# A change to a kernel

A Trainium2 kernel in Tile for eight cores. Each change is traced through the code before it is run; then its result is given, and at the end why.

## The inputs

From the reference program:

~~~python
D_MODEL = 1024
BATCH = 1
SEQ = 1024
DEPTH = 1
D_MIX = D_MODEL
D_FOX = D_MIX // 2
D_RET = D_MIX - D_FOX
FOX_HEADS = 8
FOX_HEAD_DIM = D_FOX // FOX_HEADS
RET_HEADS = 4
RET_HEAD_DIM = D_RET // RET_HEADS
D_FF = 2816
BLOCK_Q = 128
RET_CHUNK = 128
ROPE_BASE = 10000.0
LN_EPS = 1e-5
N_MOD = 9
DEEPNORM_ALPHA = (2.0 * DEPTH) ** 0.25
DEEPNORM_BETA = (8.0 * DEPTH) ** -0.25
FFN_RES_WEIGHT = 0.5
SPLITS = [D_FOX, 2 * D_FOX, 3 * D_FOX, 3 * D_FOX + FOX_HEADS,
          3 * D_FOX + FOX_HEADS + D_RET, 3 * D_FOX + FOX_HEADS + 2 * D_RET,
          3 * D_FOX + FOX_HEADS + 3 * D_RET]
D_IN_PROJ = 3 * D_FOX + FOX_HEADS + 4 * D_RET
kernel_name = "fox_retnet_hymba_macaron_deepnorm_adaln"
_first_inputs = setup_float32
_narrow_inputs = setup_float32
~~~

The reference program's inputs, by name, type and shape, before any split over the cores:

~~~text
x: bfloat16 [1, 1024, 1024]
c: bfloat16 [1, 1024]
w_ada: bfloat16 [1, 1024, 9216]
b_ada: bfloat16 [1, 9216]
ffn1_w_gate: bfloat16 [1, 1024, 2816]
ffn1_w_up: bfloat16 [1, 1024, 2816]
ffn1_w_down: bfloat16 [1, 2816, 1024]
ln1_g: bfloat16 [1, 1024]
ln1_b: bfloat16 [1, 1024]
w_in: bfloat16 [1, 1024, 3592]
fox_b_f: bfloat16 [1, 8]
ret_gn_g: bfloat16 [1, 512]
ret_gn_b: bfloat16 [1, 512]
w_o: bfloat16 [1, 1024, 1024]
ln2_g: bfloat16 [1, 1024]
ln2_b: bfloat16 [1, 1024]
ffn2_w_gate: bfloat16 [1, 1024, 2816]
ffn2_w_up: bfloat16 [1, 1024, 2816]
ffn2_w_down: bfloat16 [1, 2816, 1024]
ln3_g: bfloat16 [1, 1024]
ln3_b: bfloat16 [1, 1024]
~~~

## The kernel

This version passes the check below.

~~~python
from contextlib import ExitStack
import numpy as np
import ml_dtypes
from concourse import bass, mybir
from concourse.libnrt import (
    PhysicalAddress,
    get_dma_mask_from_physical,
    logical_to_physical_core_id,
)
BF = mybir.dt.bfloat16
F32 = mybir.dt.float32
ALU = mybir.AluOpType
ACTF = mybir.ActivationFunctionType
AX = mybir.AxisListType
POOL = mybir.EngineType.Pool
D = 1024
P = 128
KT = 8
FF = 1408
MT = 11
HD = 64
EPS = 1e-5
ALPHA = 2.0 ** 0.25
NEG = -1e30
FCH = [(0, 256), (256, 384), (640, 384), (1024, 384)]
PE, ACT, DVE, SP = (
    mybir.EngineType.PE,
    mybir.EngineType.Activation,
    mybir.EngineType.DVE,
    mybir.EngineType.SP,
)
PKW = 652
TABW = 288
def input_shard_spec():
    ax = ("core_a", "core_b", "hbm")
    return {
        "c": (None, ax),
        "w_ada": (None, ax, None),
        "ffn1_w_gate": (None, None, "hbm"),
        "ffn1_w_up": (None, None, "hbm"),
        "ffn1_w_down": (None, "hbm", None),
        "ffn2_w_gate": (None, None, "hbm"),
        "ffn2_w_up": (None, None, "hbm"),
        "ffn2_w_down": (None, "hbm", None),
        "ret_gn_g": (None, "hbm"),
        "ret_gn_b": (None, "hbm"),
    }
def const_table():
    i = np.arange(P)
    ident = np.eye(P)
    trineg = np.where(i[None, :] <= i[:, None], 0.0, NEG)
    tri = (i[:, None] <= i[None, :]).astype(np.float64)
    sel = (i[:, None] % 32 == np.arange(4)[None, :]).astype(np.float64)
    t = np.concatenate([ident, tri, trineg, sel], axis=1)
    return t.astype(ml_dtypes.bfloat16)
def core_table():
    out = np.zeros((8, P, TABW), np.float32)
    inv = (10000.0 ** (-np.arange(64, dtype=np.float32) / 64)).astype(np.float32)
    for r in range(8):
        g, h = r // 2, r % 2
        t = out[r]
        for b, ch in enumerate((g, 7 - g)):
            pos = (ch * P + np.arange(P)).astype(np.float32)
            ang = (pos[:, None] * inv[None, :]).astype(np.float32).astype(np.float64)
            t[:, b * 128 : b * 128 + 64] = np.cos(ang)
            t[:, b * 128 + 64 : b * 128 + 128] = np.sin(ang)
            i = ch * P + np.arange(P, dtype=np.float64) - 512.0
            for hh in range(2):
                gam = 1.0 - 2.0 ** (-5.0 - (2 * h + hh))
                t[:, 256 + 2 * b + hh] = gam ** (-i) * 128 ** -0.5
                t[:, 260 + 2 * b + hh] = gam**i
                t[:, 264 + 2 * b + hh] = 0.5 * gam ** (2 * i)
            n, o = ((3, 0), (7, 3))[b]
            for c in range(n):
                t[:, 268 + o + c] = 1.0 if c < ch else 0.0
                t[:, 278 + o + c] = 0.0 if c < ch else NEG
    return out
def phys_of_rank(arm, rank):
    base = arm.logical - arm.logical % 8
    return logical_to_physical_core_id(base + rank, arm.node_id_4, trn_type="TRN2")
def take(mask, taken, n):
    free = [e for e in range(16) if (mask >> e) & 1 and not (taken >> e) & 1]
    assert len(free) >= n, (mask, taken, n)
    return sum(1 << e for e in free[:n])
def fan_out(cc, me, dests, per):
    pinned = {}
    taken = 0
    order = sorted(dests, key=lambda d: bin(get_dma_mask_from_physical(me, d[0])).count("1"))
    for d in order:
        m = take(get_dma_mask_from_physical(me, d[0]), taken, per)
        taken |= m
        pinned[d[0]] = m
    return pinned
def pair_send(tc, cc, out, in_, sem):
    for arm in tc.SwitchCoreId([POOL], n=128):
        me = arm.pa.phys
        p = PhysicalAddress.from_phys(me ^ 1)
        mask = get_dma_mask_from_physical(me, me ^ 1) & 0xFFFF
        cc.remote_dma_fused(
            [
                bass.RemoteDMATransfer(
                    dma_engine_mask=mask,
                    src=in_,
                    dst=bass.Dst(out, rid=p.rid, pnc=p.pnc, write_sem=sem.sem),
                )
            ]
        )
def group_send(tc, cc, in_, sem, ranks_of, slot_of, per):
    for arm in tc.SwitchCoreId([POOL], n=256):
        me = arm.pa.phys
        rank = arm.logical % 8
        out = slot_of(rank)
        dests = [(phys_of_rank(arm, r), out, in_) for r in ranks_of(rank)]
        masks = fan_out(cc, me, dests, per)
        tr = []
        for ph, o, i_ in dests:
            pa = PhysicalAddress.from_phys(ph)
            tr.append(
                bass.RemoteDMATransfer(
                    dma_engine_mask=masks[ph],
                    src=i_,
                    dst=bass.Dst(o, rid=pa.rid, pnc=pa.pnc, write_sem=sem.sem),
                )
            )
        cc.remote_dma_fused(tr)
def kernel(tc, ins, outs):
    nc = tc.nc
    out = outs[0]
    pid = nc.partition_id()
    g = pid // 2
    hp = pid % 2
    cst_d = nc.inline_tensor(const_table(), name="cst_tab")
    tab_d = nc.inline_tensor(core_table(), name="core_tab")
    def after(later, earlier):
        tc.add_manual_dep(
            later.ins,
            earlier.ins.name,
            mybir.DependencyInfo(mybir.DependencyClass.Sync, mybir.DependencyReason.DATA),
            reason="paced load",
        )
    with ExitStack() as es:
        sb = es.enter_context(tc.sbuf_pool(name="sb", bufs=1))
        wp = es.enter_context(tc.sbuf_pool(name="wp", bufs=1))
        rp = es.enter_context(tc.sbuf_pool(name="rp", bufs=1))
        wk = es.enter_context(tc.sbuf_pool(name="wk", bufs=1))
        ps = es.enter_context(tc.psum_pool(name="ps", bufs=1))
        def mm(dt=F32, shape=None):
            return ps.tile(shape or [P, 512], dt, name="mmt", tag="mm", bufs=4)
        rm = [rp.tile([P, 8, n], F32, name=f"rm{n}") for n in (16, 24, 32)]
        rpr = [[rp.tile([P, D], BF, name=f"rpr{s}{b}") for b in range(2)] for s in range(2)]
        rpr.append(rpr[0])
        rpk = [rp.tile([P, 4, PKW], BF, name=f"rpk{b}") for b in range(2)]
        rst = [rp.tile([P, 4, 256], BF, name=f"rst{b}") for b in range(2)]
        finall = rp.tile([P, 8, D], BF, name="finall")
        adab = finall[:].rearrange("p a b -> p (a b)")
        shared = [t[:] for t in rm] + [t[:] for r in rpr[:2] for t in r] + [t[:] for t in rpk + rst] + [finall[:]]
        cc = es.enter_context(
            tc.collective(replica_groups=[list(range(8))], shared_outs=shared, sems=24)
        )
        sems = list(cc.sems)
        es.enter_context(tc.manual_schedule(engines={PE, ACT, DVE, SP, POOL}))
        def sem():
            return sems.pop(0)
        paced = []
        def wload(out_, in_, lag=2, first=None):
            i = nc.sync.dma_start(out=out_, in_=in_)
            if first is not None:
                after(i, first)
            elif len(paced) >= lag:
                after(i, paced[-lag])
            paced.append(i)
            return i
        cin = sb.tile([P, 1], BF, name="cin")
        nc.sync.dma_start(out=cin[:], in_=ins["c"][0, :].unsqueeze(1))
        ada = sb.tile([P, 2048], BF, name="ada", tag="ff")
        nc.sync.dma_start(out=ada[:], in_=ins["w_ada"][0, :, 0:2048])
        cst = sb.tile([P, 388], BF, name="cst")
        nc.scalar.dma_start(out=cst[:], in_=cst_d[:, :])
        ident = cst[:, 0:128]
        tri = cst[:, 128:256]
        trineg = cst[:, 256:384]
        vrow = sb.tile([104, P], BF, name="vrow")
        nc.scalar.dma_start(out=vrow[0:72, :], in_=ins["b_ada"][0, :].rearrange("(a b) -> a b", b=P))
        xr = [sb.tile([P, D], BF, name=f"xr{b}", tag=f"xa{b}") for b in range(2)]
        row = [g * 128, (7 - g) * 128]
        for b in range(2):
            nc.sync.dma_start(out=xr[b][:], in_=ins["x"][0, bass.ds(row[b], 128), :])
        cact = sb.tile([P, 1], BF, name="cact")
        nc.scalar.activation(cact[:], cin[:], ACTF.Silu)
        for j, n in enumerate(("ln1_g", "ln1_b", "ln2_g", "ln2_b")):
            nc.scalar.dma_start(
                out=vrow[72 + 8 * j : 80 + 8 * j, :], in_=ins[n][0, :].rearrange("(a b) -> a b", b=P)
            )
        tab = sb.tile([P, TABW], F32, name="tab")
        nc.scalar.dma_start(out=tab[:], in_=tab_d[bass.ds(pid, 1), :, :].squeeze(0))
        def gu_tile(i):
            return wp.tile([P, 2, KT, FCH[i][1]], BF, name=f"gu{i}", tag=f"gu{i}")
        def load_gu(tag, t, i, first=None, parts=(0, 1)):
            c0, cs = FCH[i]
            for j in parts:
                n = ("gate", "up")[j]
                src = ins[f"{tag}_w_{n}"][0, :, c0 : c0 + cs].rearrange("(k p) c -> p k c", p=P)
                wload(t[:, j, :, :], src, first=first if j == parts[0] else None)
        def lk(gu, j, k, m):
            c = m * P
            for (c0, cs), w in zip(FCH, gu):
                if c0 <= c < c0 + cs:
                    return w[:, j, k, c - c0 : c - c0 + P]
        def load_dn(tag):
            dw = []
            for n in range(2):
                d = wp.tile([P, MT, 512], BF, name=f"dw{n}", tag=f"dw{n}")
                src = ins[f"{tag}_w_down"][0, :, n * 512 : n * 512 + 512].rearrange("(m p) c -> p m c", p=P)
                for m0, m1 in ((0, 6), (6, 11)):
                    wload(d[:, m0:m1, :], src[:, m0:m1, :])
                dw.append(d)
            return dw
        brow = {}
        def load_brow(q):
            for n in ("g", "b"):
                t = sb.tile([P, D], BF, name=f"br{q}{n}", tag=f"br{q % 2}{n}")
                wload(t[:], ins[f"ln{q}_{n}"][0, :].partition_broadcast(P))
                brow[q, n] = t
        gu1 = [gu_tile(i) for i in range(4)]
        load_gu("ffn1", gu1[0], 0, parts=(0,))
        mod = sb.tile([P, 72], F32, name="mod")
        vcol = sb.tile([P, 104], F32, name="vcol")
        c0s = (0, 16, 40, 72)
        def ada_mm(q, src):
            n = c0s[q + 1] - c0s[q]
            p = mm()
            for j in range(n):
                nc.tensor.matmul(p[:, j : j + 1], src[:, j * P : (j + 1) * P], cact[:], start=True, stop=True)
            t = sb.tile([P, n], F32, name=f"adap{q}")
            cp = nc.vector.tensor_copy(t[:], p[:, 0:n])
            s = sem()
            group_send(tc, cc, t[:], s, lambda r: list(range(8)), lambda r: rm[q][:, r, :], 2)
            cc.wait_inc(s, 16, acquire=[rm[q][:]])
            return cp
        def ada_sum(q):
            c0, c1 = c0s[q], c0s[q + 1]
            nc.vector.tensor_reduce(mod[:, c0:c1], rm[q][:].rearrange("p r f -> p f r"), axis=AX.X, op=ALU.add)
            nc.vector.tensor_tensor(mod[:, c0:c1], mod[:, c0:c1], vcol[:, c0:c1], ALU.add)
        gb = {}
        AB = {}
        modb = sb.tile([P, 72], BF, name="modb")
        def gate_rows(q, c0, scale):
            t = sb.tile([P, D], BF, name=f"gb{q}")
            nc.vector.tensor_copy(modb[:, c0 : c0 + 8], mod[:, c0 : c0 + 8])
            for n in range(2):
                p = mm()
                for k in range(4):
                    col = c0 + n * 4 + k
                    nc.tensor.matmul(
                        p[:, k * P : (k + 1) * P],
                        modb[:, col : col + 1].to_broadcast([P, P]),
                        ident,
                        start=True,
                        stop=True,
                    )
                nc.scalar.mul(t[:, n * 512 : (n + 1) * 512], p[:], scale)
            gb[q] = t
        def ln_cols(q, sh, sc, lg):
            a = sb.tile([P, 8], F32, name=f"lnA{q}")
            b = sb.tile([P, 8], F32, name=f"lnB{q}")
            s_ = sb.tile([P, 8], F32, name=f"lnS{q}")
            nc.vector.tensor_scalar(s_[:], mod[:, sc : sc + 8], 1.0, None, ALU.add)
            nc.vector.tensor_tensor(a[:], s_[:], vcol[:, lg : lg + 8], ALU.mult)
            nc.vector.tensor_tensor(b[:], s_[:], vcol[:, lg + 8 : lg + 16], ALU.mult)
            nc.vector.tensor_tensor(b[:], b[:], mod[:, sh : sh + 8], ALU.add)
            AB[q] = (a, b)
        cp0 = ada_mm(0, ada)
        load_gu("ffn1", gu1[0], 0, first=cp0, parts=(1,))
        for i in range(1, 4):
            load_gu("ffn1", gu1[i], i)
        wload(adab[:, 0:3072], ins["w_ada"][0, :, 2048:5120])
        W1 = load_dn("ffn1")
        for c0 in (3072, 5120):
            wload(adab[:, c0 : c0 + 2048], ins["w_ada"][0, :, c0 + 2048 : c0 + 4096])
        load_brow(1)
        xT = sb.tile([P, KT, 256], BF, name="xT", tag="hx")
        for b in range(2):
            p = mm(BF, [P, KT, P])
            for k in range(KT):
                nc.tensor.transpose(p[:, k, :], xr[b][:, k * P : (k + 1) * P], ident)
            (nc.vector.tensor_copy if b == 0 else nc.scalar.copy)(xT[:, :, b * P : (b + 1) * P], p[:])
        vp = mm(BF, [P, 1024])
        nc.tensor.transpose(vp[:, 0:104], vrow[:], ident[0:104, 0:104])
        nc.scalar.copy(vcol[:], vp[:, 0:104])
        ada_sum(0)
        sc1 = sb.tile([P, 8], F32, name="sc1")
        nc.vector.tensor_scalar(sc1[:], mod[:, 8:16], 1.0, None, ALU.add)
        hT1 = sb.tile([P, KT, 256], BF, name="hT1", tag="hh")
        for k in range(KT):
            if k % 4 != 3:
                nc.vector.tensor_scalar(
                    hT1[:, k, :], xT[:, k, :], sc1[:, k : k + 1], mod[:, k : k + 1], ALU.mult, ALU.add
                )
            else:
                nc.scalar.activation(
                    hT1[:, k, :], xT[:, k, :], ACTF.Identity, bias=mod[:, k : k + 1], scale=sc1[:, k : k + 1]
                )
        diag = sb.tile([P, 10, P], BF, name="diag")
        m01 = sb.tile([P, 10], BF, name="m01")
        nc.gpsimd.memset(adab[:, 7168:8192], 0.0)
        nc.gpsimd.tensor_copy(m01[:], tab[:, 268:278])
        for c in range(10):
            nc.gpsimd.tensor_scalar(diag[:, c, :], ident, tab[:, 268 + c : 269 + c], None, ALU.mult)
        lfx = []
        for b in range(2):
            t = sb.tile([P, 2, 4, 32], BF, name=f"lfx{b}")
            nc.gpsimd.memset(t[:], 0.0)
            lfx.append(t)
            nc.gpsimd.tensor_scalar(xr[b][:], xr[b][:], ALPHA, None, ALU.mult)
        ff1 = sb.tile([P, MT, 256], BF, name="ff1", tag="ff")
        for m in range(9):
            if m == 8:
                ada_mm(1, adab[:, 0:3072])
            p = mm()
            for j in range(2):
                for k in range(KT):
                    nc.tensor.matmul(
                        p[:, j * 256 : j * 256 + 256], lk(gu1, j, k, m), hT1[:, k, :], start=k == 0, stop=k == KT - 1
                    )
            t = wk.tile([P, 256], BF, name="sil", bufs=3)
            nc.scalar.activation(t[:], p[:, 0:256], ACTF.Silu)
            nc.vector.tensor_tensor(ff1[:, m, :], t[:], p[:, 256:512], ALU.mult)
        def gate_up(gu, hT, ff, b, m0, nm, tanh):
            p = mm()
            for i in range(nm):
                for j in range(2):
                    for k in range(KT):
                        nc.tensor.matmul(
                            p[:, (j * nm + i) * P : (j * nm + i + 1) * P],
                            lk(gu, j, k, m0 + i),
                            hT[:, k, b * P : (b + 1) * P],
                            start=k == 0,
                            stop=k == KT - 1,
                        )
            w = nm * P
            t = wk.tile([P, 256], BF, name="sil", bufs=3)
            if tanh:
                th = wk.tile([P, 256], F32, name="tng", tag="f1k", bufs=4)
                nc.scalar.activation(th[:, 0:w], p[:, 0:w], ACTF.Tanh, scale=0.5)
                nc.vector.scalar_tensor_tensor(t[:, 0:w], th[:, 0:w], 1.0, p[:, 0:w], ALU.add, ALU.mult)
            else:
                nc.scalar.activation(t[:, 0:w], p[:, 0:w], ACTF.Silu)
            nc.vector.tensor_tensor(
                ff[:, m0 : m0 + nm, b * P : (b + 1) * P],
                t[:, 0:w].rearrange("p (a b) -> p a b", a=nm),
                p[:, w : 2 * w].rearrange("p (a b) -> p a b", a=nm),
                ALU.mult,
            )
        gate_up(gu1, hT1, ff1, 0, 9, 2, False)
        wi = ins["w_in"][0, :, :].rearrange("(k p) c -> p k c", p=P)
        win = []
        for i, (parts, n) in enumerate(
            (
                (((1024, 256), (1536, 4)), 260),
                (((0, 256), (512, 256)), 512),
                (((1544, 256), (2056, 256)), 512),
                (((2568, 256), (3080, 256)), 512),
            )
        ):
            t = wp.tile([P, KT, n], BF, name=f"win{i}", tag=f"gu{i}")
            off = 0
            for base, w in parts:
                wload(t[:, :, off : off + w], wi[:, :, bass.ds(hp * w + base, w)])
                off += w
            win.append(t)
        wvl, wqk, wrq, wrv = win
        gnb = sb.tile([P, 2, 256], BF, name="gnb")
        nc.sync.dma_start(out=gnb[:, 0, :], in_=ins["ret_gn_g"][0, :].partition_broadcast(P))
        nc.sync.dma_start(out=gnb[:, 1, :], in_=ins["ret_gn_b"][0, :].partition_broadcast(P))
        bfc = sb.tile([P, 4], BF, name="bfc")
        nc.sync.dma_start(out=bfc[:], in_=ins["fox_b_f"][0, bass.ds(hp * 4, 4)].partition_broadcast(P))
        wo = wp.tile([P, 4, D], BF, name="wo")
        for j in range(2):
            wload(
                wo[:, 2 * j : 2 * j + 2, :],
                ins["w_o"][0, bass.ds(hp * 256 + 512 * j, 256), :].rearrange("(a p) c -> p a c", p=P),
            )
        load_brow(2)
        def rsqrt_half(v, n):
            y = wk.tile([P, n], F32, name=f"rsq{n}", bufs=2)
            t = wk.tile([P, n], F32, name=f"rst{n}", bufs=2)
            i32 = mybir.dt.int32
            nc.vector.tensor_scalar(
                y[:].bitcast(i32), v[:].bitcast(i32), -0.5, float(0x5F3759DF - (1 << 22)), ALU.mult, ALU.add
            )
            for _ in range(2):
                if n == 1:
                    nc.vector.scalar_tensor_tensor(t[:], y[:], v[:], y[:], ALU.mult, ALU.mult)
                else:
                    nc.vector.tensor_tensor(t[:], y[:], y[:], ALU.mult)
                    nc.vector.tensor_tensor(t[:], t[:], v[:], ALU.mult)
                nc.vector.scalar_tensor_tensor(y[:], t[:], 1.5, y[:], ALU.subtract, ALU.mult)
            return y
        class Red:
            def __init__(self, stage, b, resid):
                self.stage, self.b, self.resid = stage, b, resid
                self.s = wk.tile([P, D], BF, name="spart", bufs=2)
                self.y = wk.tile([P, D], BF, name="ysum", bufs=2)
                self.rv = rpr[stage][b]
                self.st = wk.tile([P, 2, 6], F32, name="bnst", bufs=2)
                self.halves = []
            def part(self, n, nmm, lhs, rhs):
                p = mm()
                for i in range(nmm):
                    nc.tensor.matmul(p[:], lhs(i), rhs(i, n), start=i == 0, stop=i == nmm - 1)
                sl = slice(n * 512, (n + 1) * 512)
                nc.vector.tensor_tensor(self.s[:, sl], p[:], gb[self.stage][:, sl], ALU.mult)
                sm = sem()
                pair_send(tc, cc, self.rv[:, sl], self.s[:, sl], sm)
                cc.wait_inc(sm, 16, acquire=[self.rv[:, sl]])
                nc.vector.tensor_tensor(self.y[:, sl], self.resid[:, sl], self.s[:, sl], ALU.add)
            def half_norm(self, n):
                sl = slice(n * 512, (n + 1) * 512)
                nc.vector.tensor_tensor(self.y[:, sl], self.y[:, sl], self.rv[:, sl], ALU.add)
                self.halves.append(n)
                return nc.vector.bn_stats(self.st[:, n, :], self.y[:, sl])
            def norm(self, cols=None):
                y, st = self.y, self.st
                for n in range(2):
                    if n not in self.halves:
                        self.half_norm(n)
                ag = wk.tile([P, 2], F32, name="bnag", bufs=2)
                nc.vector.bn_aggr(ag[:], st[:].rearrange("p a b -> p (a b)"))
                v = wk.tile([P, 1], F32, name="vhalf", bufs=2)
                nc.vector.tensor_scalar(v[:], ag[:, 1:2], 0.5, 0.5 * EPS, ALU.mult, ALU.add)
                r = rsqrt_half(v, 1)
                w = D if cols is None else 512
                z = wk.tile([P, w], BF, name="zn", bufs=2, tag="zn" if cols is None else "qkraw")
                src = y[:] if cols is None else y[:, cols]
                nc.vector.tensor_scalar(z[:], src, ag[:, 0:1], r[:], ALU.subtract, ALU.mult)
                return z
        def next_h(q, b, z, hT):
            A, B = AB[q]
            dv, ac = (0, 1, 2, 3, 4), (5, 6, 7)
            pp = {}
            for ks in (dv, ac):
                p = mm(BF, [P, KT, P])
                for k in ks:
                    nc.tensor.transpose(p[:, k, :], z[:, k * P : (k + 1) * P], ident)
                pp[ks] = p
            for k in dv:
                nc.vector.tensor_scalar(
                    hT[:, k, b * P : (b + 1) * P], pp[dv][:, k, :], A[:, k : k + 1], B[:, k : k + 1], ALU.mult, ALU.add
                )
            for k in ac:
                nc.scalar.activation(
                    hT[:, k, b * P : (b + 1) * P], pp[ac][:, k, :], ACTF.Identity, bias=B[:, k : k + 1], scale=A[:, k : k + 1]
                )
        def affine(dst, z, q):
            nc.vector.tensor_tensor(dst, z[:], brow[q, "g"][:], ALU.mult)
            nc.vector.tensor_tensor(dst, dst, brow[q, "b"][:], ALU.add)
        def scale_brow(q):
            for n in ("g", "b"):
                nc.vector.tensor_scalar(brow[q, n][:], brow[q, n][:], ALPHA, None, ALU.mult)
        ada_sum(1)
        gate_rows(0, 16, 0.5)
        ln_cols(0, 24, 32, 72)
        hT2 = sb.tile([P, KT, 256], BF, name="hT2", tag="hx")
        x2 = [sb.tile([P, D], BF, name=f"x2{b}") for b in range(2)]
        R = [Red(0, b, xr[b]) for b in range(2)]
        def down1(b, n):
            R[b].part(n, MT, lambda i: ff1[:, i, b * P : (b + 1) * P], lambda i, n: W1[n][:, i, :])
        down1(0, 0)
        down1(0, 1)
        gate_up(gu1, hT1, ff1, 1, 9, 2, False)
        scale_brow(1)
        R[0].half_norm(0)
        down1(1, 0)
        zA = R[0].norm()
        next_h(0, 0, zA, hT2)
        down1(1, 1)
        W2 = load_dn("ffn2")
        qT, pk, rqT, rv, stt, sgs, rgx = [], [], [], [], [], [], []
        for b in range(2):
            pk.append(sb.tile([P, PKW], BF, name=f"pk{b}"))
            qT.append(sb.tile([P, 2, P], BF, name=f"qT{b}"))
            rqT.append(sb.tile([P, 2, 2, P], BF, name=f"rqkT{b}"))
            rv.append(sb.tile([P, 256], BF, name=f"rv{b}"))
            rgx.append(sb.tile([P, 256], BF, name=f"rgx{b}"))
            stt.append(sb.tile([P, 256], BF, name=f"st{b}"))
            sgs.append(sb.tile([P, 2, 256], BF, name=f"sg{b}"))
        def vaug(t):
            return t[:, 256:516].rearrange("p (h d) -> p h d", h=4)
        for b in range(2):
            nc.gpsimd.memset(vaug(pk[b])[:, :, 64:65], 1.0)
        qrs = [None, None]
        quad = lambda r: [2 * q + r % 2 for q in range(4)]
        def hs(b, k):
            return hT2[:, k, b * P : (b + 1) * P]
        nlfs = [None, None]
        def ip1(b):
            p1 = mm()
            for k in range(KT):
                nc.tensor.matmul(p1[:, 0:260], hs(b, k), wvl[:, k, :], start=k == 0, stop=k == KT - 1)
            xl = wk.tile([P, 4], F32, name="xl")
            nc.vector.tensor_tensor(xl[:], p1[:, 256:260], bfc[:], ALU.add)
            nlf = wk.tile([P, 4], F32, name="nlf")
            nc.scalar.activation(nlf[:], xl[:], ACTF.Softplus, scale=-1.0)
            nc.scalar.copy(vaug(pk[b])[:, :, 0:64], p1[:, 0:256].rearrange("p (h d) -> p h d", h=4))
            nlfs[b] = nlf
        def ip1b(b):
            nlf = nlfs[b]
            lp = pk[b][:, 516:524].rearrange("p (s h) -> p s h", s=2)
            nc.vector.tensor_copy(lp[:, 0, :], nlf[:])
            nc.vector.tensor_tensor(lp[:, 1, :], nlf[:], lp[:, 0, :], ALU.subtract)
            for s in range(2):
                nc.vector.tensor_copy(lfx[b][:, s, :, 0:4], lp[:, s, :].unsqueeze(1).to_broadcast([P, 4, 4]))
        def ip2(b):
            p2 = mm()
            for j in (2, 3, 0, 1):
                for k in range(KT):
                    nc.tensor.matmul(
                        p2[:, j * P : (j + 1) * P], wqk[:, k, j * P : (j + 1) * P], hs(b, k), start=k == 0, stop=k == KT - 1
                    )
            nc.scalar.copy(pk[b][:, 0:256], p2[:, 256:512])
            nc.scalar.mul(qT[b][:].rearrange("p a b -> p (a b)"), p2[:, 0:256], HD**-0.5)
        def ip2b(b):
            pkb = pk[b]
            pn = mm()
            for s in range(2):
                nc.tensor.matmul(
                    pn[:, 0:128], lfx[b][:, s, :, :].rearrange("p a b -> p (a b)"), tri, start=s == 0, stop=s == 1
                )
            ncv = pkb[:, 524:652]
            nc.vector.tensor_copy(ncv, pn[:, 0:128])
            for o in (32, 96):
                nc.vector.tensor_tensor(ncv[o : o + 32, :], pn[o : o + 32, 0:128], ncv[o : o + 32, :], ALU.subtract)
            sm = sem()
            group_send(
                tc, cc, pkb[:], sm, quad,
                (lambda r: rpk[0][:, r // 2, :]) if b == 0 else (lambda r: rpk[1][:, 3 - r // 2, :]),
                4,
            )
            cc.wait_inc(sm, 16, acquire=[rpk[b][:]])
        def ip3(b):
            p3 = mm()
            for k in range(KT):
                nc.tensor.matmul(p3[:], hs(b, k), wrq[:, k, :], start=k == 0, stop=k == KT - 1)
            qk = wk.tile([P, 4, P], BF, name="qkraw", bufs=2)
            nc.scalar.copy(qk[:, 0:2, :].rearrange("p a b -> p (a b)"), p3[:, 0:256])
            for hh in range(2):
                nc.scalar.mul(
                    qk[:, 2 + hh, :], p3[:, 256 + hh * P : 384 + hh * P], tab[:, 256 + 2 * b + hh : 257 + 2 * b + hh]
                )
            cosb = tab[:, b * 128 : b * 128 + 64].unsqueeze(1).to_broadcast([P, 4, 64])
            sinb = tab[:, b * 128 + 64 : b * 128 + 128].unsqueeze(1).to_broadcast([P, 4, 64])
            qr = wk.tile([P, 4, P], BF, name="qrot", bufs=2)
            t1, t2 = qk[:, :, 0:64], qk[:, :, 64:128]
            for eng, tag, u, w, op, o in (
                (nc.vector, "rtd", t1, t2, ALU.subtract, qr[:, :, 0:64]),
                (nc.gpsimd, "rtp", t2, t1, ALU.add, qr[:, :, 64:128]),
            ):
                ta = wk.tile([P, 4, 64], F32, name=tag + "a", tag="f1k", bufs=4)
                tb = wk.tile([P, 4, 64], F32, name=tag + "b", tag="f1k", bufs=4)
                eng.tensor_tensor(ta[:], u, cosb, ALU.mult)
                eng.tensor_tensor(tb[:], w, sinb, ALU.mult)
                eng.tensor_tensor(o, ta[:], tb[:], op)
            qrs[b] = qr
        def ip4(b):
            p4 = mm()
            for k in range(KT):
                nc.tensor.matmul(p4[:], hs(b, k), wrv[:, k, :], start=k == 0, stop=k == KT - 1)
            nc.scalar.copy(rv[b][:], p4[:, 0:256])
            nc.scalar.copy(rgx[b][:], p4[:, 256:512])
        def ip5(b):
            qr = qrs[b]
            pst = mm()
            for hh in range(2):
                nc.tensor.matmul(
                    pst[:, hh * P : (hh + 1) * P], qr[:, 2 + hh, :], rv[b][:, hh * P : (hh + 1) * P], start=True, stop=True
                )
            pt = mm(BF, [P, 4, P])
            for j in range(4):
                nc.tensor.transpose(pt[:, j, :], qr[:, j, :], ident)
            nc.scalar.copy(stt[b][:], pst[:, 0:256])
            sm = sem()
            group_send(
                tc, cc, stt[b][:], sm, quad,
                (lambda r: rst[0][:, r // 2, :]) if b == 0 else (lambda r: rst[1][:, 3 - r // 2, :]),
                4,
            )
            cc.wait_inc(sm, 16, acquire=[rst[b][:]])
            nc.vector.tensor_copy(rqT[b][:].rearrange("p a b c -> p (a b) c"), pt[:])
        def gate(b):
            t = wk.tile([P, 256], F32, name="tnh", tag="f1k", bufs=4)
            nc.scalar.activation(t[:], rgx[b][:], ACTF.Tanh, scale=0.5)
            sg = wk.tile([P, 256], BF, name="sgt", bufs=2)
            nc.vector.scalar_tensor_tensor(sg[:], t[:], 1.0, rgx[b][:], ALU.add, ALU.mult)
            nc.gpsimd.tensor_tensor(sgs[b][:, 0, :], sg[:], gnb[:, 0, :], ALU.mult)
            nc.gpsimd.tensor_tensor(sgs[b][:, 1, :], sg[:], gnb[:, 1, :], ALU.mult)
        mixs = [sb.tile([P, 512], BF, name=f"mix{b}") for b in range(2)]
        mixT = [sb.tile([P, 4, P], BF, name=f"mixT{b}") for b in range(2)]
        slots = [[(0, c) for c in range(3)], [(0, c) for c in range(4)] + [(1, c) for c in range(3)]]
        runs = [[(0, 3, 0)], [(0, 4, 0), (4, 3, 1)]]
        class Att:
            def __init__(self, b):
                self.b = b
                self.ns = len(slots[b])
                self.sp, self.pe, self.pT = {}, {}, {}
                self.po = None
            def bias(self):
                b, ns = self.b, self.ns
                mo = 3 * b
                pt = mm()
                for c in range(ns - 1, -1, -1):
                    t, s_ = slots[b][c]
                    w = m01[:, mo + c : mo + c + 1].to_broadcast([P, P])
                    for s in range(2):
                        nc.tensor.matmul(
                            pt[:, 0 : 4 * (c + 1)],
                            w,
                            rpk[t][:, s_, 516 + 4 * s : 520 + 4 * s].unsqueeze(1).to_broadcast([P, c + 1, 4]),
                            start=c == ns - 1 and s == 0,
                            stop=c == 0 and s == 1,
                        )
                bo = wk.tile([P, ns, 4], F32, name="bo", bufs=2)
                nc.vector.scalar_tensor_tensor(
                    bo[:],
                    pt[:, 0 : 4 * ns].rearrange("p (c h) -> p c h", h=4),
                    -1.0,
                    tab[:, 278 + mo : 278 + mo + ns].unsqueeze(2).to_broadcast([P, ns, 4]),
                    ALU.mult,
                    ALU.add,
                )
                bm = wk.tile([P, ns, 4], BF, name="bm", bufs=2)
                nc.vector.tensor_copy(bm[:], bo[:])
                for o in (32, 96):
                    r = slice(o, o + 32)
                    nc.vector.tensor_tensor(bm[r, :, :], bo[r, :, :], bm[r, :, :], ALU.subtract)
                self.bm = bm
            def score(self, h):
                b, ns = self.b, self.ns
                pr, ho = h // 2, (h % 2) * 64
                q = qT[b][ho : ho + 64, pr, :]
                sp = ps.tile([P, 8, P], F32, name="spt", tag="s", bufs=2)
                sel = cst[ho : ho + 64, 384 + h : 385 + h].to_broadcast([64, P])
                o = sp[:, ns, :]
                nc.tensor.matmul(o, ident, trineg, start=True, stop=False)
                nc.tensor.matmul(o, q, pk[b][ho : ho + 64, pr * P : (pr + 1) * P], start=False, stop=False)
                nc.tensor.matmul(o, sel, pk[b][ho : ho + 64, 524:652], start=False, stop=True)
                for s0, n, t in runs[b]:
                    o = sp[:, s0 : s0 + n, :]
                    nc.tensor.matmul(o, q, rpk[t][ho : ho + 64, 0:n, pr * P : (pr + 1) * P], start=True, stop=False)
                    nc.tensor.matmul(o, sel, rpk[t][ho : ho + 64, 0:n, 524:652], start=False, stop=False)
                    nc.tensor.matmul(
                        o,
                        cst[ho : ho + 64, 384:385].to_broadcast([64, P]),
                        self.bm[ho : ho + 64, s0 : s0 + n, h].unsqueeze(2).to_broadcast([64, n, P]),
                        start=False,
                        stop=True,
                    )
                nm = wk.tile([P, 1], F32, name="nm", bufs=2)
                nc.vector.tensor_reduce(
                    nm[:], sp[:, 0 : ns + 1, :].rearrange("p c k -> p (c k)"), axis=AX.X, op=ALU.max, negate=True
                )
                pe = wk.tile([P, 8, P], BF, name="pexp", bufs=2)
                nc.scalar.activation(pe[:, 0 : ns + 1, :], sp[:, 0 : ns + 1, :], ACTF.Exp, bias=nm[:])
                self.pe[h] = pe
            def turn(self, h):
                ns = self.ns
                pe = self.pe[h]
                pT = wk.tile([P, 8, P], BF, name="pT", bufs=2)
                for c0 in range(0, ns + 1, 4):
                    ptp = mm(BF, [P, 8, P])
                    for c in range(4):
                        nc.tensor.transpose(ptp[:, c, :], pe[:, c0 + c, :], ident)
                    (nc.scalar.copy if c0 == 0 else nc.vector.tensor_copy)(pT[:, c0 : c0 + 4, :], ptp[:, 0:4, :])
                self.pT[h] = pT
            def value(self, h):
                b, ns = self.b, self.ns
                if self.po is None:
                    self.po = mm()
                for c in range(ns + 1):
                    v = (
                        pk[b][:, 256 + h * 65 : 321 + h * 65]
                        if c == ns
                        else rpk[slots[b][c][0]][:, slots[b][c][1], 256 + h * 65 : 321 + h * 65]
                    )
                    nc.tensor.matmul(
                        self.po[:, h * 65 : (h + 1) * 65], self.pT[h][:, c, :], v, start=c == 0, stop=c == ns
                    )
            def finish(self):
                b, ns = self.b, self.ns
                den = wk.tile([P, 4], F32, name="den", bufs=2)
                po = self.po[:, 0:260].rearrange("p (h d) -> p h d", h=4)
                nc.vector.reciprocal(den[:], po[:, :, 64])
                nc.vector.tensor_tensor(
                    mixs[b][:, 0:256].rearrange("p (h d) -> p h d", h=4),
                    po[:, :, 0:64],
                    den[:].unsqueeze(2).to_broadcast([P, 4, 64]),
                    ALU.mult,
                )
        sTs, states = [None, None], [None, None]
        def ret_state(b):
            sl = slots[b]
            psS = mm()
            for c, (t, s_) in enumerate(sl):
                nc.tensor.matmul(
                    psS[:, 0:256], diag[:, 3 * b + c, :], rst[t][:, s_, :], start=c == 0, stop=c == len(sl) - 1
                )
            psT = mm()
            for hh in range(2):
                nc.tensor.matmul(
                    psT[:, hh * P : (hh + 1) * P], rqT[b][:, 1, hh, :], rqT[b][:, 0, hh, :], start=True, stop=True
                )
            state = wk.tile([P, 2, P], BF, name="state", bufs=2)
            nc.scalar.copy(state[:].rearrange("p a b -> p (a b)"), psS[:, 0:256])
            sT = wk.tile([P, 2, P], BF, name="sTm", bufs=2)
            nc.vector.tensor_tensor(
                sT[:], psT[:, 0:256].rearrange("p (a b) -> p a b", a=2), tri.unsqueeze(1).to_broadcast([P, 2, P]), ALU.mult
            )
            sTs[b], states[b] = sT, state
        def ret_out(b):
            sT, state = sTs[b], states[b]
            pro = mm()
            for hh in range(2):
                o = pro[:, hh * P : (hh + 1) * P]
                nc.tensor.matmul(o, sT[:, hh, :], rv[b][:, hh * P : (hh + 1) * P], start=True, stop=False)
                nc.tensor.matmul(o, rqT[b][:, 0, hh, :], state[:, hh, :], start=False, stop=True)
            ag = wk.tile([P, 2, 2], F32, name="gag", bufs=2)
            sts = []
            for hh in range(2):
                st = wk.tile([P, 6], F32, name="gst", bufs=2)
                nc.vector.bn_stats(st[:], pro[:, hh * P : (hh + 1) * P])
                sts.append(st)
            for hh in range(2):
                nc.vector.bn_aggr(ag[:, hh, :], sts[hh][:])
            v = wk.tile([P, 2], F32, name="gr", bufs=2)
            nc.vector.tensor_tensor(v[:], ag[:, :, 1], tab[:, 264 + 2 * b : 266 + 2 * b], ALU.mult)
            nc.vector.tensor_scalar(v[:], v[:], 0.5 * EPS, None, ALU.add)
            r = rsqrt_half(v, 2)
            nc.vector.tensor_tensor(r[:], r[:], tab[:, 260 + 2 * b : 262 + 2 * b], ALU.mult)
            z = wk.tile([P, 256], BF, name="gnz", bufs=2)
            for hh in range(2):
                nc.vector.tensor_scalar(
                    z[:, hh * P : (hh + 1) * P],
                    pro[:, hh * P : (hh + 1) * P],
                    ag[:, hh, 0:1],
                    r[:, hh : hh + 1],
                    ALU.subtract,
                    ALU.mult,
                )
            nc.gpsimd.tensor_tensor(z[:], z[:], sgs[b][:, 0, :], ALU.mult)
            nc.gpsimd.tensor_tensor(mixs[b][:, 256:512], z[:], sgs[b][:, 1, :], ALU.add)
        def mix_turn(b):
            for j in (2, 0):
                p = mm(BF, [P, 4, P])
                for i in range(2):
                    nc.tensor.transpose(p[:, i, :], mixs[b][:, (j + i) * P : (j + i + 1) * P], ident)
                (nc.vector.tensor_copy if j == 0 else nc.scalar.copy)(mixT[b][:, j : j + 2, :], p[:, 0:2, :])
        def mix_out(b):
            r = Red(1, b, x2[b])
            for n in range(2):
                r.part(n, 4, lambda i: mixT[b][:, i, :], lambda i, n: wo[:, i, n * 512 : n * 512 + 512])
            return r
        ip1(0)
        R[1].half_norm(0)
        R[1].half_norm(1)
        ip2(0)
        zB = R[1].norm()
        ip1b(0)
        ip3(0)
        ip2b(0)
        ip4(0)
        next_h(0, 1, zB, hT2)
        ip5(0)
        nc.vector.tensor_scalar(gnb[:], gnb[:], 0.5, None, ALU.mult)
        ada_mm(2, adab[:, 3072:7168])
        ip1(1)
        affine(x2[0][:], zA, 1)
        ip1b(1)
        affine(x2[1][:], zB, 1)
        load_brow(3)
        ip2(1)
        ip2b(1)
        A_, B_ = Att(0), Att(1)
        A_.bias()
        A_.score(0)
        ada_sum(2)
        ln_cols(1, 48, 56, 88)
        ip3(1)
        A_.score(1)
        ip4(1)
        gu2 = [gu_tile(i) for i in range(4)]
        for i in range(4):
            load_gu("ffn2", gu2[i], i)
        A_.turn(0)
        A_.score(2)
        A_.value(0)
        gate_rows(1, 40, 1.0)
        ip5(1)
        A_.turn(1)
        A_.score(3)
        A_.value(1)
        ret_state(0)
        gate(0)
        A_.turn(2)
        A_.value(2)
        B_.bias()
        ret_out(0)
        A_.turn(3)
        B_.score(0)
        A_.value(3)
        A_.finish()
        gate(1)
        B_.score(1)
        mix_turn(0)
        RA = mix_out(0)
        B_.turn(0)
        B_.score(2)
        B_.value(0)
        ret_state(1)
        B_.turn(1)
        B_.score(3)
        B_.value(1)
        RA.half_norm(0)
        RA.half_norm(1)
        scale_brow(2)
        hT3 = sb.tile([P, KT, 256], BF, name="hT3", tag="hh")
        x3 = [sb.tile([P, D], BF, name=f"x3{b}", tag=f"xa{b}") for b in range(2)]
        zA = RA.norm()
        ret_out(1)
        B_.turn(2)
        next_h(1, 0, zA, hT3)
        B_.value(2)
        B_.turn(3)
        ff2 = sb.tile([P, MT, 256], BF, name="ff2", tag="ff")
        def gu(b, pair):
            gate_up(gu2, hT3, ff2, b, 2 * pair, min(2, MT - 2 * pair), True)
        gu(0, 0)
        B_.value(3)
        B_.finish()
        gu(0, 1)
        mix_turn(1)
        gate_rows(2, 64, 0.25)
        RB = mix_out(1)
        affine(x3[0][:], zA, 2)
        def down(b):
            r = Red(2, b, x3[b])
            for n in range(2):
                r.part(n, MT, lambda i: ff2[:, i, b * P : (b + 1) * P], lambda i, n: W2[n][:, i, :])
            return r
        hcols = bass.ds(hp * 512, 512)
        def final(b, z):
            nc.vector.tensor_tensor(z[:], z[:], brow[3, "g"][:, hcols], ALU.mult)
            nc.vector.tensor_tensor(z[:], z[:], brow[3, "b"][:, hcols], ALU.add)
            sm = sem()
            fb = finall[:, 4 * b : 4 * b + 4, :]
            for arm in tc.SwitchCoreId([POOL], n=256):
                me, rank = arm.pa.phys, arm.logical % 8
                ph = phys_of_rank(arm, 0)
                pa = PhysicalAddress.from_phys(ph)
                slot = 4 * b + (rank // 2 if b == 0 else 3 - rank // 2)
                c0 = rank % 2 * 512
                cc.remote_dma_fused(
                    [
                        bass.RemoteDMATransfer(
                            dma_engine_mask=take(get_dma_mask_from_physical(me, ph), 0, 8),
                            src=z[:],
                            dst=bass.Dst(finall[:, slot, c0 : c0 + 512], rid=pa.rid, pnc=pa.pnc, write_sem=sm.sem),
                        )
                    ]
                )
                if rank == 0:
                    cc.wait_inc(sm, 64, acquire=[fb])
            return fb
        def store(b, fb):
            return nc.sync.dma_start(
                out=out[0, 512 * b : 512 * b + 512, :].rearrange("(s p) c -> p s c", p=P), in_=fb
            )
        for i in range(2, 4):
            gu(0, i)
        RB.half_norm(0)
        RB.half_norm(1)
        zB = RB.norm()
        gu(0, 4)
        next_h(1, 1, zB, hT3)
        gu(0, 5)
        RA = down(0)
        affine(x3[1][:], zB, 2)
        for i in range(2):
            gu(1, i)
        RA.half_norm(0)
        RA.half_norm(1)
        zA = RA.norm(hcols)
        gu(1, 2)
        fA = final(0, zA)
        for i in range(3, 6):
            gu(1, i)
        RB = down(1)
        RB.half_norm(0)
        last = RB.half_norm(1)
        after(store(0, fA), last)
        zB = RB.norm(hcols)
        store(1, final(1, zB))
~~~

## The check

Each version is built for the chip and then run in the instruction-level simulator with its race detector on. The run must end, and the outputs must be finite and agree with the reference within bounds. A version can fail by a data race, a semaphore race, a deadlock, NaN or inf, wrong values, a read of memory that it has not written, or a refusal by the build. The simulator fills memory that was never written with NaN and refuses most reads of bytes that still belong to an earlier tile. Tile gives a tile its slot at its first write; tiles of one tag take their slots in the order in which the code first writes them, while other ready work may be reordered; a deadlock over slots is found when the kernel is built.

## Change 1, to the kernel above

~~~diff
--- before.py
+++ after.py
@@ -203,7 +203,7 @@
                 wload(t[:, j, :, :], src, first=first if j == parts[0] else None)
         def lk(gu, j, k, m):
             c = m * P
-            for (c0, cs), w in zip(FCH, gu):
+            for (c0, cs), w in zip(FCH, [gu[i] for i in range(4)]):
                 if c0 <= c < c0 + cs:
                     return w[:, j, k, c - c0 : c - c0 + P]
         def load_dn(tag):
@@ -385,16 +385,16 @@
             y = wk.tile([P, n], F32, name=f"rsq{n}", bufs=2)
             t = wk.tile([P, n], F32, name=f"rst{n}", bufs=2)
             i32 = mybir.dt.int32
-            nc.vector.tensor_scalar(
+            nc.gpsimd.tensor_scalar(
                 y[:].bitcast(i32), v[:].bitcast(i32), -0.5, float(0x5F3759DF - (1 << 22)), ALU.mult, ALU.add
             )
             for _ in range(2):
-                if n == 1:
-                    nc.vector.scalar_tensor_tensor(t[:], y[:], v[:], y[:], ALU.mult, ALU.mult)
-                else:
-                    nc.vector.tensor_tensor(t[:], y[:], y[:], ALU.mult)
-                    nc.vector.tensor_tensor(t[:], t[:], v[:], ALU.mult)
-                nc.vector.scalar_tensor_tensor(y[:], t[:], 1.5, y[:], ALU.subtract, ALU.mult)
+                for c in range(n):
+                    k = slice(c, c + 1)
+                    nc.gpsimd.tensor_scalar(t[:, k], y[:, k], v[:, k], y[:, k], ALU.mult, ALU.mult)
+                for c in range(n):
+                    k = slice(c, c + 1)
+                    nc.gpsimd.tensor_scalar(y[:, k], t[:, k], 1.5, y[:, k], ALU.subtract, ALU.mult)
             return y
         class Red:
             def __init__(self, stage, b, resid):
@@ -413,9 +413,9 @@
                 sm = sem()
                 pair_send(tc, cc, self.rv[:, sl], self.s[:, sl], sm)
                 cc.wait_inc(sm, 16, acquire=[self.rv[:, sl]])
-                nc.vector.tensor_tensor(self.y[:, sl], self.resid[:, sl], self.s[:, sl], ALU.add)
             def half_norm(self, n):
                 sl = slice(n * 512, (n + 1) * 512)
+                nc.vector.tensor_tensor(self.y[:, sl], self.resid[:, sl], self.s[:, sl], ALU.add)
                 nc.vector.tensor_tensor(self.y[:, sl], self.y[:, sl], self.rv[:, sl], ALU.add)
                 self.halves.append(n)
                 return nc.vector.bn_stats(self.st[:, n, :], self.y[:, sl])
@@ -427,7 +427,7 @@
                 ag = wk.tile([P, 2], F32, name="bnag", bufs=2)
                 nc.vector.bn_aggr(ag[:], st[:].rearrange("p a b -> p (a b)"))
                 v = wk.tile([P, 1], F32, name="vhalf", bufs=2)
-                nc.vector.tensor_scalar(v[:], ag[:, 1:2], 0.5, 0.5 * EPS, ALU.mult, ALU.add)
+                nc.gpsimd.tensor_scalar(v[:], ag[:, 1:2], 0.5, 0.5 * EPS, ALU.mult, ALU.add)
                 r = rsqrt_half(v, 1)
                 w = D if cols is None else 512
                 z = wk.tile([P, w], BF, name="zn", bufs=2, tag="zn" if cols is None else "qkraw")
@@ -470,10 +470,12 @@
         gate_up(gu1, hT1, ff1, 1, 9, 2, False)
         scale_brow(1)
         R[0].half_norm(0)
+        R[0].half_norm(1)
+        zA = R[0].norm()
         down1(1, 0)
-        zA = R[0].norm()
+        down1(1, 1)
         next_h(0, 0, zA, hT2)
-        down1(1, 1)
+        ada_mm(2, adab[:, 3072:7168])
         W2 = load_dn("ffn2")
         qT, pk, rqT, rv, stt, sgs, rgx = [], [], [], [], [], [], []
         for b in range(2):
@@ -665,11 +667,11 @@
                 ns = self.ns
                 pe = self.pe[h]
                 pT = wk.tile([P, 8, P], BF, name="pT", bufs=2)
-                for c0 in range(0, ns + 1, 4):
-                    ptp = mm(BF, [P, 8, P])
-                    for c in range(4):
-                        nc.tensor.transpose(ptp[:, c, :], pe[:, c0 + c, :], ident)
-                    (nc.scalar.copy if c0 == 0 else nc.vector.tensor_copy)(pT[:, c0 : c0 + 4, :], ptp[:, 0:4, :])
+                ptp = mm(BF, [P, 8, P])
+                for c in range(ns + 1):
+                    nc.tensor.transpose(ptp[:, c, :], pe[:, c, :], ident)
+                cp = nc.vector.tensor_copy if h % 2 == 0 else nc.scalar.copy
+                cp(pT[:, 0 : ns + 1, :], ptp[:, 0 : ns + 1, :])
                 self.pT[h] = pT
             def value(self, h):
                 b, ns = self.b, self.ns
@@ -731,10 +733,10 @@
             for hh in range(2):
                 nc.vector.bn_aggr(ag[:, hh, :], sts[hh][:])
             v = wk.tile([P, 2], F32, name="gr", bufs=2)
-            nc.vector.tensor_tensor(v[:], ag[:, :, 1], tab[:, 264 + 2 * b : 266 + 2 * b], ALU.mult)
-            nc.vector.tensor_scalar(v[:], v[:], 0.5 * EPS, None, ALU.add)
+            nc.gpsimd.tensor_tensor(v[:], ag[:, :, 1], tab[:, 264 + 2 * b : 266 + 2 * b], ALU.mult)
+            nc.gpsimd.tensor_scalar(v[:], v[:], 0.5 * EPS, None, ALU.add)
             r = rsqrt_half(v, 2)
-            nc.vector.tensor_tensor(r[:], r[:], tab[:, 260 + 2 * b : 262 + 2 * b], ALU.mult)
+            nc.gpsimd.tensor_tensor(r[:], r[:], tab[:, 260 + 2 * b : 262 + 2 * b], ALU.mult)
             z = wk.tile([P, 256], BF, name="gnz", bufs=2)
             for hh in range(2):
                 nc.vector.tensor_scalar(
@@ -762,83 +764,94 @@
         R[1].half_norm(0)
         R[1].half_norm(1)
         ip2(0)
+        ip1b(0)
         zB = R[1].norm()
-        ip1b(0)
         ip3(0)
+        ip4(0)
         ip2b(0)
-        ip4(0)
         next_h(0, 1, zB, hT2)
         ip5(0)
         nc.vector.tensor_scalar(gnb[:], gnb[:], 0.5, None, ALU.mult)
-        ada_mm(2, adab[:, 3072:7168])
         ip1(1)
+        ip1b(1)
+        A_, B_ = Att(0), Att(1)
+        ip2(1)
+        ip2b(1)
+        A_.bias()
+        gu2 = {}
+        def next_gu(i):
+            gu2[i] = gu_tile(i)
+            load_gu("ffn2", gu2[i], i)
+        next_gu(0)
+        next_gu(1)
+        units = [(A_, h) for h in range(4)] + [(B_, h) for h in range(4)]
+        def S(u):
+            units[u][0].score(units[u][1])
+        def T(u):
+            units[u][0].turn(units[u][1])
+        def V(u):
+            units[u][0].value(units[u][1])
+        S(0)
+        ip3(1)
+        next_gu(2)
+        ret_state(0)
+        S(1)
         affine(x2[0][:], zA, 1)
-        ip1b(1)
+        ip4(1)
+        next_gu(3)
+        T(0)
+        S(2)
+        ada_sum(2)
+        ln_cols(1, 48, 56, 88)
+        gate(0)
+        ret_out(0)
+        ip5(1)
+        gate_rows(1, 40, 1.0)
+        T(1)
+        S(3)
+        V(0)
+        B_.bias()
+        T(2)
+        S(4)
+        V(1)
         affine(x2[1][:], zB, 1)
         load_brow(3)
-        ip2(1)
-        ip2b(1)
-        A_, B_ = Att(0), Att(1)
-        A_.bias()
-        A_.score(0)
-        ada_sum(2)
-        ln_cols(1, 48, 56, 88)
-        ip3(1)
-        A_.score(1)
-        ip4(1)
-        gu2 = [gu_tile(i) for i in range(4)]
-        for i in range(4):
-            load_gu("ffn2", gu2[i], i)
-        A_.turn(0)
-        A_.score(2)
-        A_.value(0)
-        gate_rows(1, 40, 1.0)
-        ip5(1)
-        A_.turn(1)
-        A_.score(3)
-        A_.value(1)
-        ret_state(0)
-        gate(0)
-        A_.turn(2)
-        A_.value(2)
-        B_.bias()
-        ret_out(0)
-        A_.turn(3)
-        B_.score(0)
-        A_.value(3)
+        T(3)
+        V(2)
+        S(5)
+        V(3)
         A_.finish()
+        mix_turn(0)
+        T(4)
+        RA = mix_out(0)
+        S(6)
         gate(1)
-        B_.score(1)
-        mix_turn(0)
-        RA = mix_out(0)
-        B_.turn(0)
-        B_.score(2)
-        B_.value(0)
         ret_state(1)
-        B_.turn(1)
-        B_.score(3)
-        B_.value(1)
+        T(5)
+        S(7)
+        V(4)
+        ret_out(1)
         RA.half_norm(0)
         RA.half_norm(1)
         scale_brow(2)
         hT3 = sb.tile([P, KT, 256], BF, name="hT3", tag="hh")
         x3 = [sb.tile([P, D], BF, name=f"x3{b}", tag=f"xa{b}") for b in range(2)]
+        T(6)
+        V(5)
         zA = RA.norm()
-        ret_out(1)
-        B_.turn(2)
+        T(7)
+        V(6)
         next_h(1, 0, zA, hT3)
-        B_.value(2)
-        B_.turn(3)
+        V(7)
+        B_.finish()
         ff2 = sb.tile([P, MT, 256], BF, name="ff2", tag="ff")
         def gu(b, pair):
             gate_up(gu2, hT3, ff2, b, 2 * pair, min(2, MT - 2 * pair), True)
         gu(0, 0)
-        B_.value(3)
-        B_.finish()
+        mix_turn(1)
         gu(0, 1)
-        mix_turn(1)
+        RB = mix_out(1)
         gate_rows(2, 64, 0.25)
-        RB = mix_out(1)
         affine(x3[0][:], zA, 2)
         def down(b):
             r = Red(2, b, x3[b])
~~~

### Trace

1. Hunks in diff order.
- `lk`: zips `FCH` with `[gu[i] for i in range(4)]`. Python indexing only.
- `rsqrt_half`: DVE ops become `nc.gpsimd.tensor_scalar` ops, per column. Tiles `rsq{n}`, `rst{n}`, `v`.
- `Red.part`/`half_norm`: the `resid + s` add moves into `half_norm`. Tags `spart`, `ysum`.
- `Red.norm`: `v` is computed on GpSimd.
- Stage 0: `R[0].half_norm(1)` and `norm` go before `down1(1, 0)`. `ada_mm(2, ...)` moves up, ahead of `load_dn("ffn2")`.
- `turn`: one `ptp` bank holds up to 8 transposes, with one evacuation by DVE or ACT. Tags `mm`, `pT`.
- `ret_out`: `v` and `r` arithmetic goes to GpSimd.
- Main sequence: reordered through `S`, `T`, `V`. `gu2` becomes a dict filled by `next_gu`. Tags `gu0..3`, `br1*`, `pexp`, `pT`, `zn`, `mm`, `s`.

2. `lk`. `gu1` is a list of 4 and `gu2` a dict with keys 0 to 3. The first `gate_up(gu2, ...)` is in `gu(0, 0)`, after `next_gu(3)`. For m=10, c=1280 falls in (1024, 384), giving w=gu[3], offset 256..384. It closes.

3. `rsqrt_half`: are the operands legal and the arithmetic equal? All of `y`, `t`, `v`, `ag`, `tab` are SBUF, so the GpSimd ban on PSUM is not touched. The new forms have pointer scalars `v[:, k]`, `y[:, k]`, both `[P, 1]` fp32, or the immediate 1.5 with one pointer.
First trip, n=1: t = (y*v)*y, then y = (t-1.5)*y, the old expression with the old rounding order. The sign flips twice over two trips and ends positive.
For n=2, columns 0 and 1 each use their own slice, and t is complete before y is rewritten. Old code formed (y*y)*v; only rounding differs.
The seed is an int32 view times -0.5 plus a constant. The Trainium skill says the ordinary elementwise path on GpSimd computes in fp32, which is what this seed needs; a rounding difference in the integer is absorbed by two Newton steps.

4. Can GpSimd instructions in this chain read stale bytes? The GPSIMD page warns about partitions written by a different Q7 core. Here each op reads the partitions it writes, so core k reads only its own 16; the GpSimd-to-GpSimd edges are tile accesses too, and Tile adds their waits. The cross-engine edges (DVE `bn_aggr` to GpSimd `v`, GpSimd `y` to DVE `z`) are tile accesses and get semaphores. It closes.

5. `half_norm` move: who writes `s`, `resid`, `y` before the read? `s[:, sl]` is written in `part`, which precedes each `half_norm`. `y` is now first written in `half_norm`, and `bn_stats` reads it afterwards.
`spart` has two slots: R0, R1, mix RA, mix RB, down RA, down RB. Mix RA's first write needs R0's last reader, `R[0].half_norm(1)`, traced far earlier. Mix RB needs R1's half_norms, also earlier. Down RA needs mix RA's; down RB needs mix RB's, traced before `RA = down(0)`. First writes of `ysum` follow the same order.
`resid`: `xr[1]` (tag `xa1`) is last read in `R[1].half_norm`, before `x3[1]` is written. `x2[0]` is written by `affine` before `RA.half_norm`, `x2[1]` before `RB.half_norm`.

6. Does the peer overwrite `rpr[0][b]` (also stage 2) too early? A peer's stage 2 send follows its stage 1 `RA.half_norm` on DVE, which needs this core's stage 1 send. That send needs `s` from DVE, after R0 and R1 half_norms in DVE program order. DVE is strict FIFO, and the send waits on the later DVE result. The order survives the moved add.

7. `ada_mm(2)` earlier: source columns `adab[:, 3072:7168]` are 32 blocks of 128, matching 72-40=32 columns, and their loads were issued before `load_brow(1)`. It writes `rm[2]`, used by no other round; 8 senders times 2 give 16, the waited value. `finall` is overwritten remotely only in `final`, which follows from this exchange. Semaphore pops: ada 3, Red 6 by 2 = 12, `ip2b` 2, `ip5` 2, final 2 = 21 of 24, unchanged.

8. Does GpSimd work between sends and waits deadlock the cores? The engine that holds `wait_inc` is not printed. Taking the strictest case, the Pool queue: each send precedes its wait in the text, each core has the same text, and each added `rsqrt_half` depends only on earlier text. Wait number k needs peers' send k, which lies behind waits below k. No cycle forms.

9. `turn`: `[P, 8, P]` bf16 is 8*128*2 = 2048 bytes, one bank. For A, ns+1=4: transposes 0..3, copy 0:4. For B, ns+1=8: 0..7, copy 0:8. `score` wrote `pe[:, 0:ns+1, :]`, and `value` reads c up to ns. Transposes overwrite and do not accumulate, so sharing the bank does no harm. The copy follows all eight by tile dependence, and each pair of bf16 is aligned.

10. Slots for `pexp` (2) and `pT` (2). S0, S1, T0, S2, T1, S3, T2, S4, T3, S5, T4, S6, T5, S7: S(u) always follows T(u-2).
T2 follows V0, T3 follows V1, T4 follows V2, T5 follows V3, T6 follows V4, T7 follows V5. The last, `T(7)`, is after `V(5)` and before `V(6)`, as two slots allow. `B_.bias()` precedes S(4), and `bm` has two slots, so A's survives.

11. PSUM `mm` (4): A's `po` lives from V(0) to `A_.finish()`, B's from V(4) to `B_.finish()`. B's starts after A's ends. Other helpers hold at most two tiles: `next_h` 2, `ret_state` 2, `ip5` 2. The maximum is 3. `spt` takes two banks by two slots, each freed within `score`.

12. Weight tags: `next_gu(0)` replaces `wvl`, last read in `ip1(1)`; `next_gu(1)` replaces `wqk`, last read in `ip2(1)`; `next_gu(2)` follows `ip3(1)`; `next_gu(3)` follows `ip4(1)`. `load_dn("ffn2")` follows `down1(1, 1)`. `load_brow(3)` reuses `br1*`, after both `affine(x2[..], .., 1)`. None of these SP loads waits on text behind it.

13. Could a producer now come after its reader? `ip1b(b)` precedes `ip2b(b)`; one `nlf` slot is freed by `ip1b(0)` before `ip1(1)`. `A_.bias` follows `ip2b(1)`. `ret_state(0)` follows `ip5(0)`, `ret_state(1)` follows `ip5(1)`. `gate(b)` precedes `ret_out(b)`. `ada_sum(2)` precedes `gate_rows(1, 40, 1.0)`, which precedes `mix_out(0)`; `gate_rows(2, ...)` precedes `down`. Both `ret_out` calls precede their `mix_turn`. `zA` and `zB` are read by `affine(x2...)` before being rebound, which also frees `zn`.

14. Nothing found leads to a failure. The riskiest access is the delayed read of `s` and `rv` in `half_norm` with two `spart` slots; it is closed by the half_norms standing ahead of each third `part`. Remaining doubt lies in the builder's treatment of the int32 `tensor_scalar` on GpSimd, on which the Trainium skill states no prohibition. The forecast is a pass.

Verdict before the run: it passes the check (chance of passing: 85 in 100).

### Result

The version passed the check.

## Why change 1 passed

A near version read memory that it had not written, or went out of bounds:

~~~text
concourse.bass_interp.WorkerFailure: Worker process crashed during simulation: 1 (exit code 1), 2 (exit code 1), 3 (exit code 1), 4 (exit code 1), 5 (exit code 1), 7 (exit code 1), 8 (exit code 1)
Worker 1 raised RuntimeError: Attempt to read data for sbuf tensor sg0_2025 (id: 94) accessed memory that's uninitialized
(The other workers' errors are in this exception's `raised`, and on stderr.)
~~~

From that version to this one:

~~~diff
--- before.py
+++ after.py
@@ -804,4 +804,5 @@
         ada_sum(2)
         ln_cols(1, 48, 56, 88)
+        gate(0)
         ret_out(0)
         ip5(1)
@@ -810,5 +811,4 @@
         S(3)
         V(0)
-        gate(0)
         B_.bias()
         T(2)
~~~

The easiest place to break was the order of `gate(0)` and `ret_out(0)`. `sgs[0]` is written only in `gate`, by `nc.gpsimd.tensor_tensor(sgs[b][:, 0, :], sg[:], gnb[:, 0, :], ALU.mult)` and its twin for index 1. `ret_out` reads both halves: `nc.gpsimd.tensor_tensor(z[:], z[:], sgs[b][:, 0, :], ALU.mult)` and the add into `mixs[b][:, 256:512]`. Tile makes a reader wait only for a write traced before it, so a read traced ahead of its only writer has nothing to wait for.

In this version `gate(0)` stands directly before `ret_out(0)`. The near version had `ret_out(0)`, then `ip5(1)` and more, and `gate(0)` only after `V(0)`. Its message names `sg0_2025`, which matches `name=f"sg{b}"` with b=0, as uninitialized. That is the tile whose writer the differing lines move. `gate(1)` likewise precedes `ret_out(1)`, through `ret_state(1)` and the S, T and V calls between.

The gate's own inputs are ready: `rgx[0]` from `ip4(0)`, and `gnb` halved after `ip5(0)`.

The trace in hindsight. The forecast was right. Step 13 decided it, with "`gate(b)` precedes `ret_out(b)`"; the near version breaks exactly that order.

Step 8 is loose: "The engine that holds `wait_inc` is not printed" supposes that some engine holds it, though the step then argues from the strictest case. By default `cc.wait_inc` only declares a count and holds no engine; later accesses to the `acquire=` buffers wait. The no-deadlock finding stands.

Step 11 says "The maximum is 3": one `po` plus two helper tiles is 3 of 4, which holds.

Step 7's count, 3+12+2+2+2=21 of 24, recounts correctly.

Step 14 wrongly names `rv` among the delayed reads: the add that moved into `half_norm` reads `resid` and `s`, while the add that reads `rv` already stood there before the change. The finding on the `spart` slots is not affected.

The pass settles step 14's doubt about the int32 `tensor_scalar` on GpSimd for the build and simulator only; on a chip it is not run.

To carry over. When a change reorders helper calls that share tiles through Python lists, check for each helper that the call writing a tile is traced before the call reading it, here `gate(b)` before `ret_out(b)`.
